# A change to a kernel

A Trainium2 kernel in Tile. Each change is traced through the code before it is run; then its result is given, and at the end why.

## The inputs

From the reference program:

~~~python
D_MODEL = 1024
BATCH = 1
SEQ = 512
DEPTH = 2
CHUNK = 64
HEAD_DIM = 64
N_MIX_HEADS = D_MODEL // HEAD_DIM
MEM_HEADS = 4
SELF_HEADS = N_MIX_HEADS - MEM_HEADS
SWA_KV_HEADS = 3
SWA_GROUP = SELF_HEADS // SWA_KV_HEADS
WINDOW = 128
WINDOW_CHUNKS = WINDOW // CHUNK
ROT_DIM = HEAD_DIM // 4
ROT_HALF = ROT_DIM // 2
ROPE_THETA = 500000.0
FOX_BLOCK = 128
MEM_LEN = 256
D_FF = ((8 * D_MODEL // 3 + 127) // 128) * 128
N_EXPERTS = 8
TOP_K = 2
EXPERT_BLOCK = 128
LN_EPS = 1e-5
NEG = -1e30
ATTN_SCALE = HEAD_DIM ** -0.5
DN_ALPHA = (2.0 * DEPTH) ** 0.25
DN_BETA = (8.0 * DEPTH) ** -0.25
N_SWA_LAYERS = (DEPTH + 1) // 2
N_FOX_LAYERS = DEPTH // 2
SWA_IN = (SELF_HEADS + 2 * SWA_KV_HEADS + MEM_HEADS) * HEAD_DIM
FOX_IN = (3 * SELF_HEADS + MEM_HEADS) * HEAD_DIM + SELF_HEADS
kernel_name = "hybrid_swa_fox_memxattn_deepnorm_moe"
_drawn_inputs = setup_inputs
def setup_inputs(seed: int = 0) -> dict:
    key = jax.random.key(seed)
    ks = jax.random.split(key, 20)
    nrm = jax.random.normal
    f32 = jnp.float32
    x = nrm(ks[0], (BATCH, SEQ, D_MODEL), f32)
    mem = nrm(ks[1], (BATCH, MEM_LEN, D_MODEL), f32)
    offset = jax.random.randint(ks[2], (BATCH, 1), 0, 1 << 16, dtype=jnp.int32)
    positions = offset + jnp.arange(SEQ, dtype=jnp.int32)[None, :]
    sd = D_MODEL ** -0.5
    sf = D_FF ** -0.5
    return {
        "x": x,
        "mem": mem,
        "positions": positions,
        "w_in_swa": nrm(ks[3], (N_SWA_LAYERS, D_MODEL, SWA_IN), f32) * sd,
        "attn_sinks": nrm(ks[4], (N_SWA_LAYERS, SELF_HEADS), f32) * 0.5,
        "w_in_fox": nrm(ks[5], (N_FOX_LAYERS, D_MODEL, FOX_IN), f32) * sd,
        "b_forget": jax.random.uniform(ks[6], (N_FOX_LAYERS, SELF_HEADS), f32, 1.0, 4.0),
        "w_mem_kv": nrm(ks[7], (DEPTH, D_MODEL, 2 * MEM_HEADS * HEAD_DIM), f32) * sd,
        "w_out": nrm(ks[8], (DEPTH, D_MODEL, D_MODEL), f32) * sd * DN_BETA,
        "ln_attn_g": 1.0 + 0.02 * nrm(ks[9], (DEPTH, D_MODEL), f32),
        "ln_attn_b": 0.02 * nrm(ks[10], (DEPTH, D_MODEL), f32),
        "w_ffn_in": nrm(ks[11], (N_SWA_LAYERS, D_MODEL, 2 * D_FF), f32) * sd,
        "w_ffn_out": nrm(ks[12], (N_SWA_LAYERS, D_FF, D_MODEL), f32) * sf * DN_BETA,
        "w_router": nrm(ks[13], (N_FOX_LAYERS, D_MODEL, N_EXPERTS), f32) * sd,
        "b_router": 0.01 * nrm(ks[14], (N_FOX_LAYERS, N_EXPERTS), f32),
        "w_exp_in": nrm(ks[15], (N_FOX_LAYERS, N_EXPERTS, D_MODEL, 2 * D_FF), f32) * sd,
        "w_exp_out": nrm(ks[16], (N_FOX_LAYERS, N_EXPERTS, D_FF, D_MODEL), f32) * sf * DN_BETA,
        "ln_ffn_g": 1.0 + 0.02 * nrm(ks[17], (DEPTH, D_MODEL), f32),
        "ln_ffn_b": 0.02 * nrm(ks[18], (DEPTH, D_MODEL), f32),
    }
def setup_inputs(seed=0):
    import zlib
    import numpy as np
    out = dict(_drawn_inputs(seed))
    spreads = {}
    factors = {'attn_sinks': 39.954, 'b_router': 3.446}
    for name, (base, spread) in spreads.items():
        noise = np.random.default_rng([zlib.crc32(name.encode()), seed]).standard_normal(out[name].shape)
        drawn = base * np.exp(spread * noise) if base else spread * noise
        out[name] = __import__('jax').numpy.asarray(drawn.astype(out[name].dtype))
    for name, factor in factors.items():
        out[name] = (out[name] * factor).astype(out[name].dtype)
    return out
~~~

## The kernel

This version passes the check below. Parts that the changes do not touch are left out, as marked.

~~~python
import math
from contextlib import ExitStack
import concourse.bass as bass
import concourse.tile as tile
from concourse import mybir
from concourse._compat import with_exitstack
FT = mybir.dt.float32
BF = mybir.dt.bfloat16
FH = mybir.dt.float16
I32 = mybir.dt.int32
AF = mybir.ActivationFunctionType
OP = mybir.AluOpType
AX = mybir.AxisListType
PSUM = bass.MemoryType.PSUM
D = 1024
S = 512
NT = S // 128
KD = D // 128
FF = 2816
KF = FF // 128
HD = 64
NH = 12
MH = 4
ML = 256
NEXP = 8
ALPHA = 4.0 ** 0.25
EPS = 1e-5
NEG = -1e30
INV_FREQ = [1.0, 0.1939227432012558, 0.03760603070259094, 0.007292664609849453,
            0.0014142135623842478, 0.00027424818836152554, 5.3182957344688475e-05, 1.0313385246263351e-05]
TWO_PI = 2.0 * math.pi
C1 = 6.28125
C2 = 1015.0 / 524288.0
C3 = TWO_PI - C1 - C2
PI_F = 3.1415925
MAGIC = 12582912.0
SW = 256.0
SX = 4.0
SM = 16.0
SA = 16.0
SQ = 8.0
SV = 8.0
SP = 4096.0
SG = 32768.0
DS = 1.0 / (SX * SW)
CS = HD ** -0.5 / (SQ * SQ)
CHUNK = 2096
PIECE = 1048
CAP = [156, 128, 148, 130, 140, 136, 168, 128]
TURN = [0, 6, 2, 5, 3, 4, 1, 7]
NDEEP = 4
LAST = NEXP - 1
CMAX = max(CAP)
FAR = 4096.0
NRAW = 3
PN = 2
KEEP = 1
PRE = 4
LDV = 2
NQK = 3
ORDS, ORDX = "WFSOTMLN", "wFSTMNLO"
SWAF = "k0+20 k1+21 k2+22 k3+23 00 10 01 11 02 12 - 03 13 - o o o o o"
FOXC = "vv vv q k hh h h - hh h h - hh h h - h h h h h h h h - - o o o oo -"
# ... lines 64 to 69 stand in the diff
GROUPS = ((0, 1024), (1024, 1024), (2048, 768))
class Weights:
    only = 0
    def __init__(self, nc, raw, hl):
        self.nc, self.raw, self.hl = nc, raw, hl
        self.first, self.chunks = [0], []
        self.dma, self.cut, self.hcut, self.hpos = 0, 0, 0, 0
        self.wait = []
        self.done = 0
        self.deep, self.more = None, 0
        self.from_ = 1 << 30
        self.piece = PIECE
        self.shut = True
    def widen(self, pool, n):
        self.deep, self.more = pool, n
    def add(self, *parts):
        for src, n in parts:
            assert n <= CHUNK
            self.chunks.append([src, n, None, None])
        self.first.append(len(self.chunks))
        return len(self.first) - 2
    def load(self):
        while self.dma < len(self.chunks):
            i = self.dma - self.from_
            if i >= 0 and self.shut:
                return
            pool, back = self.raw, NRAW
            if i >= NRAW:
                if self.deep is None:
                    return
                ring = NRAW + self.more
                pool = self.raw if i % ring < NRAW else self.deep
                back = ring
            if self.dma >= self.cut + back:
                return
            c = self.chunks[self.dma]
            t = c[2] = pool.tile([128, CHUNK], FT, name="raw", bufs=NRAW if pool is self.raw else self.more)
            src = c[0]() if callable(c[0]) else c[0]
            self.nc.sync.dma_start(split_like(t[:, :c[1]], src), src)
            self.dma += 1
            if self.only == self.dma:
                return
    def load_n(self, n):
        self.only = self.dma + n
        self.load()
        self.only = 0
    def upper(self, force):
        if self.hcut >= len(self.chunks):
            return False
        c = self.chunks[self.hcut]
        if c[3] is None:
            if self.hcut - NHL >= self.done:
                assert not force
                return False
            c[3] = [self.hl.tile([128, CHUNK], FH, name=n) for n in ("wh", "wl")]
        if c[2] is None:
            self.load()
            if c[2] is None:
                assert not force
                return False
        t, (h, l) = c[2], c[3]
        p, e = self.hpos, min(self.hpos + self.piece, c[1])
        self.nc.scalar.activation(h[:, p:e], t[:, p:e], AF.Copy, scale=SW)
        self.wait.append((t[:, p:e], h[:, p:e], l[:, p:e], e == c[1]))
        self.hpos = e
        if e == c[1]:
            self.hcut, self.hpos = self.hcut + 1, 0
        return True
    def lower(self):
        src, h, l, end = self.wait.pop(0)
        self.nc.vector.scalar_tensor_tensor(l, src, SW, h, op0=OP.mult, op1=OP.subtract)
        if end:
            self.cut += 1
            self.load()
    def tick(self, n=1, force=False):
        for _ in range(n):
            new = self.upper(force)
            if self.wait and (len(self.wait) > LAG or not new):
                self.lower()
    def need(self, i):
# ... lines 150 to 182 left out
def trunk_kernel(ctx, tc, x, mem, positions, w_in_swa, attn_sinks, w_in_fox, b_forget, w_mem_kv, w_out,
# ... lines 184 to 187 left out
    rawp = ctx.enter_context(tc.tile_pool(name="rawp", bufs=NRAW))
# ... lines 189 to 193 left out
    ps = ctx.enter_context(tc.tile_pool(name="ps", bufs=1, space=PSUM))
    ctx.enter_context(tc.manual_schedule())
    def bank(name="A"):
        return ps.tile([128, 512], FT, name="bk", tag="A", bufs=4)
    def bank2():
        return ps.tile([128, 2, 512], FT, name="bk2", tag="S", bufs=2)
# ... lines 200 to 210 left out
    W = Weights(nc, rawp, hlp)
# ... lines 212 to 256 left out
    W.from_ = len(W.chunks)
# ... lines 258 to 260 left out
    for s in range(NEXP):
        u_ei.append([add_exp(s, 0, *[((k, k + 2), (c, c + n)) for k in range(0, KD, 2)])
                     for c0, n in GROUPS for c in (c0, FF + c0)])
        if s < LAST:
# ... lines 265 to 321 left out
        R["before"] = base.tile([128, 128], BF, name="before")
        nc.vector.tensor_scalar(R["before"], jp, 0.0, None, op0=OP.is_gt)
# ... lines 324 to 334 left out
    def transposed(src, dst, t, before=lambda q: None):
# ... lines 336 to 453 left out
    def att_trans(it):
# ... lines 455 to 459 left out
        for j0 in range(0, nh * nkb, 4):
            n = min(4, nh * nkb - j0)
            b = bank().rearrange("p (k n) -> p k n", n=128)
            for j in range(n):
                hh, kb = divmod(j0 + j, nkb)
                nc.tensor.transpose(b[:, j, :], it["P"][:, hh, kb * 128:(kb + 1) * 128], identf)
            o = (slice(None), slice(j0, j0 + n))
# ... lines 467 to 486 left out
    class Att:
# ... lines 488 to 491 left out
        def step(self, it=None, fill=()):
# ... lines 493 to 506 left out
            if b:
                todo["T"] = lambda: lows.extend(att_trans(b))
# ... lines 509 to 647 left out
    W.piece = 512
# ... lines 649 to 662 left out
    W.piece = PIECE
# ... lines 664 to 1007 left out
    crow, room, full, spare, turn, first, before, ones, wr, br = [
        R[n] for n in ("crow", "room", "full", "spare", "turn", "first", "before", "ones", "wr", "br")]
# ... lines 1010 to 1047 left out
    def turn1(t):
        pT[t] = op.tile([128, 2, KD, 128], FH, name="P", bufs=3)
        transposed(xtok[:, t, :], (pT[t][:, 0], pT[t][:, 1]), 0, lambda q: pair(t, q))
# ... lines 1051 to 1064 left out
        W.shut = False
# ... lines 1066 to 1070 left out
                                 start=i == 0, stop=i == t)
        c = slice(t0, t1)
        cross(posm[:, c], posm[:, c],
              pb[:, 32 + t0 * NEXP:32 + t1 * NEXP].rearrange("p (t e) -> p t e", e=NEXP), OP.add)
    def first_list(t0, t1):
        n = t1 - t0
        own = small.tile([128, NT, NEXP], FT, name="own")[:, :n]
        cross(own, posm[:, t0:t1], oh0[:, None, :].to_broadcast([128, n, NEXP]), OP.mult)
        nc.vector.tensor_reduce(pos0[:, t0:t1], own, axis=AX.X, op=OP.add)
        for t in range(t0, t1):
            nc.vector.tensor_scalar(oh_[0][:, t, :CAP[0]], iota_c[:, :CAP[0]], pos0[:, t:t + 1], None, op0=OP.is_equal)
    C0 = CAP[0]
    CM = min(C0, 128)
    xe_out = []
    def choose(js, ts):
        for j in js:
            i, k = divmod(j, KD)
            for t in ts:
                v = rows_of(i, t)[:, k // 4, k % 4 * 128:k % 4 * 128 + 128]
                o = xe_out[i][:, k // 4, k % 4 * CM:k % 4 * CM + CM]
                nc.tensor.matmul(o, v, oh_[0][:, t, :CM], start=k % 4 == 0 and t == 0, stop=t == NT - 1,
                                 skip_group_check=True)
                if C0 > CM:
                    o = xe_out[2][:, j * (C0 - CM):(j + 1) * (C0 - CM)]
                    nc.tensor.matmul(o, v, oh_[0][:, t, CM:C0], start=j == 0 and t == 0, stop=t == NT - 1,
                                     skip_group_check=True)
    def chosen_to(XA, i, parts, f):
        for q in parts:
            if q < 2:
                o, v = XA[i][:, 4 * q:4 * q + 4, :CM], xe_out[i][:, q, :4 * CM]
            elif C0 > CM:
                n = KD * (C0 - CM)
                o, v = XA[i][:, :, CM:C0], xe_out[2][:, i * n:i * n + n]
            else:
                continue
            f(o, v.rearrange("p (k c) -> p k c", k=o.shape[1]))
    oh_ = []
    def aside(t, h, k):
        if (t, h, k) == (2, 0, 3):
            route(0)
        if (t, h, k) == (3, 0, 3):
            route(1)
            ranks(0, 2, *rank_tmp())
        if (t, h, k) == (3, 0, 5):
            turn1(2)
        if (t, h, k) == (3, 1, 3):
            route(2)
            ranks(2, 3, *rank_tmp())
        if (t, h, k) == (3, 1, 11):
            oh_.append(op.tile([128, NT, CMAX], FH, name="PTh", bufs=2))
            pb3 = bank()
            choice(pb3)
            places_of(0, 3, pb3)
        if (t, h, k) == (3, 1, 15):
            xe_out.extend([bank2(), bank2(), bank()])
    def fox_all():
        yield from mem_items(Qm, KM1, VM1, op, 6)
        for p in range(4):
            yield from fox_items(p)
        for pair in zip(fox_items(4), fox_items(5)):
            yield from pair
        yield from (None,) * 3
    def fox_fills(n):
        for ch in n:
            if ch == "v":
                yield v_fill(vs.pop(0))
            if ch == "h":
                p, h, w = order.pop(0)
                yield qk_fill(p, w, 256 * h, 256 * h + 256)
            if ch in "qk":
                for h in range(2):
                    order.remove((0, h, int(ch == "k")))
                yield qk_fill(0, int(ch == "k"))
            if ch == "o":
                yield lambda: out_half(u_o1, mixT, gb1, *out_left.pop(0), turn1, aside)
    out_left = [(t, h) for t in range(NT) for h in range(2)]
    gb1 = ln_load(op, ln_attn_g[1], ln_attn_b[1])
    order = [(p, h, w) for p in range(4) for h in range(2) for w in (1, 0)]
    order += [(p, h, w) for h in range(2) for p in (4, 5) for w in (1, 0)]
    for it, n in zip(fox_all(), FOXC.split(), strict=True):
        att.step(it, list(fox_fills(n)))
    assert not order and not vs
    finish(u_o1, mixT, gb1, out_left, turn1, aside)
    first_list(0, NT - 1)
    turn1(NT - 1)
    choose(range(0, 8), range(3))
    pb = bank()
    route(NT - 1, pb)
    for _ in range(4):
        W.upper(True)
    choose(range(8, 2 * KD), range(3))
    ranks(NT - 1, NT, *rank_tmp())
    places_of(NT - 1, NT, pb)
    first_list(NT - 1, NT)
    for i in range(NT):
        nc.tensor.matmul(pb[:, 64:64 + NEXP], ones, selb[:, i, :], start=i == 0, stop=i == NT - 1)
    choose(range(2 * KD), [NT - 1])
    fo.close()
    mix1.close()
    cx.close()
    deepx, dp = phase("rawd")
    W.widen(dp, NDEEP)
    W.load_n(PRE)
    mex, me = phase("moe")
    def small_t(name, shape, dt=FT):
        return me.tile(shape, dt, name=name)
    g4 = small_t("g4", V4)
    posS = small_t("posS", V3)
    XE = {}
    def blocks(s):
        return [(r, min(128, CAP[s] - r)) for r in range(0, CAP[s], 128)]
    def places(pool, col, c):
        oh = pool.tile([128, NT, CMAX], FH, name="oh", bufs=2)
        for t in range(NT):
            nc.vector.tensor_scalar(oh[:, t, :c], iota_c[:, :c], col(t), None, op0=OP.is_equal)
        return oh
    def fetch(pool, oh, n, rows_too=True):
        b = bank()
        idx = pool.tile([128, 2], I32, name="idx", bufs=2)
        to = pool.tile([128, 2], I32, name="to", bufs=2)
        rows = []
        for r, m in n:
            i = r // 128
            for t in range(NT):
                nc.tensor.matmul(b[:m, 2 * i:2 * i + 2], oh[:, t, r:r + m], tid[:, t, :], start=t == 0,
                                 stop=t == NT - 1)
        for r, m in n:
            i = r // 128
            if not rows_too:
                break
            nc.vector.tensor_copy(idx[:m, i:i + 1], b[:m, 2 * i:2 * i + 1])
            g = pool.tile([128, D], FT, name=f"xg{i}")
            nc.gpsimd.indirect_dma_start(out=g[:m, :], out_offset=None, in_=x2d,
                                         in_offset=bass.IndirectOffsetOnAxis(ap=idx[:m, i:i + 1], axis=0))
            rows.append(g)
        sums_at(pool, b, n, to)
        return rows, b, idx, to
    def sums_at(pool, b, n, to):
        w = pool.tile([128, 2], FT, name="tow", bufs=2)
        for r, m in n:
            i = r // 128
            nc.vector.scalar_tensor_tensor(w[:m, i:i + 1], b[:m, 2 * i + 1:2 * i + 2], 1.0, spare[:m, i:i + 1],
                                           op0=OP.subtract, op1=OP.mult)
            nc.vector.tensor_add(to[:m, i:i + 1], w[:m, i:i + 1], b[:m, 2 * i:2 * i + 1])
    def add_rows(y, to, i, m):
        nc.gpsimd.indirect_dma_start(out=total, out_offset=bass.IndirectOffsetOnAxis(ap=to[:m, i:i + 1], axis=0),
                                     in_=y[:m, :], in_offset=None, compute_op=OP.add)
    def flip(rows, n, xe):
        for (r, m), g in zip(n, rows):
            for q in range(2):
                b = bank().rearrange("p (k n) -> p k n", n=128)
                for k in range(4):
                    nc.tensor.transpose(b[:, k, :m], g[:m, (4 * q + k) * 128:(4 * q + k + 1) * 128],
                                        identf[:m, :m])
                o = (slice(None), slice(4 * q, 4 * q + 4), slice(r, r + m))
                high(xe[0][o], b[:, :, :m], SX)
                low(xe[1][o], b[:, :, :m], SX, xe[0][o])
    def gate_pair(pool, C, w, xe, act, i, tick, nj=2):
        wh, wl = w
        b = bank2()
        for jj in range(nj):
            f = slice(jj * 128, jj * 128 + 128)
            for s in range(2):
                for k in range(KD):
                    mm3(b[:, jj, s * C:s * C + C], wh[:, s, k, f], wl[:, s, k, f], xe[0][:, k, :C], xe[1][:, k, :C],
                        k == 0, k == KD - 1)
                tick()
        b = b[:, :nj]
        sa = pool.tile([128, 4, CMAX], FT, name="sa", bufs=nj)[:, :nj]
        j = slice(nj * i, nj * i + nj)
        def first():
            nc.scalar.activation(sa[:, :, :C], b[:, :, :C], AF.Silu, scale=DS)
        def second():
            nc.vector.scalar_tensor_tensor(sa[:, :, :C], b[:, :, C:2 * C], DS * SA, sa[:, :, :C], op0=OP.mult,
                                           op1=OP.mult)
        def third():
            high(act[0][:, j, :C], sa[:, :, :C])
        def fourth():
            low(act[1][:, j, :C], sa[:, :, :C], 1.0, act[0][:, j, :C])
        return first, second, third, fourth
    def down_group(C, w, act, acc, k0, kn, tick):
        wh, wl = w
        for d in range(4):
            f = slice(d * 128, d * 128 + 128)
            o = acc[d // 2][:, (d % 2) * C:(d % 2) * C + C]
            for k in range(kn):
                kk = k0 + k
                first = kk == 0 and d % 2 == 0
                lastk = kk == KF - 1
                nc.tensor.matmul(o, wh[:, k, f], act[0][:, kk, :C], start=first, stop=False, skip_group_check=True)
                nc.tensor.matmul(o, wh[:, k, f], act[1][:, kk, :C], start=False, stop=False, skip_group_check=True)
                nc.tensor.matmul(o, wl[:, k, f], act[0][:, kk, :C], start=False, stop=lastk, skip_group_check=True)
            tick()
    def blocks_of(C, u, n, c0, nb, xe, b, tick, passes=(0, 1, 2)):
        for kk in range(0, KD, 2):
            a = W.first[u] + kk // 2
            wh = W.need_high(a) if 2 not in passes else W.need(a)[0]
            wl = None if 2 not in passes else W.need(a)[1]
            for f in range(nb):
                o = b[:, f // 2, (f % 2) * C:(f % 2) * C + C]
                for k in (kk, kk + 1):
                    c = (k - kk) * n + c0 + f * 128
                    for p in passes:
                        w = (wl if p == 2 else wh)[:, c:c + 128]
                        nc.tensor.matmul(o, w, xe[p == 1][:, k, :C], start=p == 0 and k == 0 and f % 2 == 0,
                                         stop=p == 2 and k == KD - 1, skip_group_check=True)
            if nb == 4 or kk % 4:
                tick()
            if c0 + nb * 128 == n and 2 in passes:
                W.free(u, kk // 2 + 1)
    def quad(C, b, up, sa, act, j0, nb):
        v = b[:, :nb // 2, :2 * C].rearrange("p a (f c) -> p a f c", c=C)
        sv = sa[:, :nb, :C].rearrange("p (a f) c -> p a f c", f=2)
        j = slice(j0, j0 + nb)
        if not up:
            return [lambda: nc.scalar.activation(sv, v, AF.Silu, scale=DS)]
        return [lambda: nc.vector.scalar_tensor_tensor(sv, v, DS * SA, sv, op0=OP.mult, op1=OP.mult),
                lambda: high(act[0][:, j, :C], sa[:, :nb, :C]),
                lambda: nc.gpsimd.tensor_sub(act[1][:, j, :C], sa[:, :nb, :C], act[0][:, j, :C])]
    def down_wide(C, u, act, acc, k0, kn, tick):
        wh, wl = unit(u, D)
        for j in range(0, kn, 2):
            for d in range(KD):
                c = slice(d * 128, d * 128 + 128)
                o = acc[d // 2][:, (d % 2) * C:(d % 2) * C + C]
                for k in (j, j + 1):
                    kk = k0 + k
                    first = kk == 0 and d % 2 == 0
                    nc.tensor.matmul(o, wh[:, k, c], act[0][:, kk, :C], start=first, stop=False, skip_group_check=True)
                    nc.tensor.matmul(o, wh[:, k, c], act[1][:, kk, :C], start=False, stop=False, skip_group_check=True)
                    nc.tensor.matmul(o, wl[:, k, c], act[0][:, kk, :C], start=False, stop=kk == KF - 1,
                                     skip_group_check=True)
                if d % 4 == 3:
                    tick()
            if j + 2 < kn:
                W.free(u, j // 2 + 1)
    def rows_out(s, C, acc, g, to):
        yt = mx.tile([128, KD, CMAX], FT, name="yt")
        def lift(q):
            nc.scalar.activation(yt[:, 2 * q:2 * q + 2, :C], acc[q][:, :2 * C].rearrange("p (d c) -> p d c", c=C),
                                 AF.Copy, scale=1.0 / (SA * SW * SG))
        def turn_back(r, m, h, yr):
            i, c = r // 128, slice(512 * h, 512 * h + 512)
            b = bank()
            for d in range(4):
                nc.tensor.transpose(b[:m, d * 128:(d + 1) * 128], yt[:, 4 * h + d, r:r + m], identf)
            nc.scalar.activation(yr[:m, c], b[:m, :], AF.Identity, scale=g[:m, i:i + 1])
            if s == LAST - 1:
# ... lines 1319 to 1325 stand in the diff
        return steps
    def join(x, m, c, b, g, st):
        nc.vector.scalar_tensor_tensor(x[:m, c], b[:m, :], g, x[:m, c], op0=OP.mult, op1=OP.add)
        nc.vector.bn_stats(st, x[:m, c])
    def down_direct(C, w, act, acc, k0, kn, tick, cols=((0, 512),), between=None):
        wh, wl = w
        for c0, c1 in cols:
            o, c = (acc[0][:C, c0:c1] if len(acc) == 1 else acc[c0 // 256][:C, :256]), slice(c0, c1)
            for k in range(kn):
                kk = k0 + k
                a, b = act[0][:, kk, :C], act[1][:, kk, :C]
                nc.tensor.matmul(o, a, wh[:, k, c], start=kk == 0, stop=False, skip_group_check=True)
                nc.tensor.matmul(o, a, wl[:, k, c], start=False, stop=False, skip_group_check=True)
                nc.tensor.matmul(o, b, wh[:, k, c], start=False, stop=kk == KF - 1, skip_group_check=True)
                if k % 2:
                    tick()
            if between:
                between(c0, c1)
    def down_rows(pool, C, n, acc, put):
        yt = pool.tile([128, 4, CMAX], FT, name="yt")
        for q in range(2):
            nc.scalar.activation(yt[:, 2 * q:2 * q + 2, :C],
                                 acc[q][:, :2 * C].rearrange("p (d c) -> p d c", c=C), AF.Copy, scale=1.0 / (SA * SW))
        def later():
            for r, m in n:
                b = bank()
                for d in range(4):
                    nc.tensor.transpose(b[:m, d * 128:(d + 1) * 128], yt[:, d, r:r + m], identf)
                put(r, m, b)
        return later
    V2 = [128, NEXP, NEXP]
    a2, b2, c2 = small_t("a2", V2), small_t("b2", V2), small_t("c2", V2)
    cnt, key, slot, cntS, nits, cum8 = [small_t(n, [128, NEXP]) for n in ("cnt", "key", "slot", "cntS", "nits", "cum8")]
    ose = small_t("ose", V2)
    more = small_t("more", [128, NEXP, NT])
    toti = small_t("toti", [128, 1], I32)
    def look(o, m, v, tmp):
        cross(tmp, m, v[:, None, :].to_broadcast(V2), OP.mult)
        nc.vector.tensor_reduce(o, tmp, axis=AX.X, op=OP.add)
    top = small_t("top", [128, NEXP])
    over = small_t("over", [128, NEXP, NT])
    tot = small_t("tot", [128, 1])
    def beyond():
        nc.vector.max(out=top, in_=key)
        cross(over, top[:, :, None].to_broadcast([128, NEXP, NT]), full, OP.is_gt)
        nc.vector.tensor_reduce(tot, over.rearrange("p a b -> p (a b)"), axis=AX.X, op=OP.add)
        nc.vector.tensor_copy(toti, tot)
    def order_of():
        nc.vector.scalar_tensor_tensor(key, oh0, FAR * NEXP, first, op0=OP.mult, op1=OP.add)
        nc.vector.scalar_tensor_tensor(key, pb[:, 64:64 + NEXP], float(NEXP), key, op0=OP.mult, op1=OP.add)
        nc.vector.tensor_copy(cnt, pb[:, 64:64 + NEXP])
        cross(a2, key[:, None, :].to_broadcast(V2), key[:, :, None].to_broadcast(V2), OP.is_gt)
        nc.vector.tensor_reduce(slot, a2, axis=AX.X, op=OP.add)
        cross(ose, slot[:, None, :].to_broadcast(V2), turn[:, :, None].to_broadcast(V2), OP.is_equal)
        look(cntS, ose, cnt, b2)
        cross(more, cntS[:, :, None].to_broadcast([128, NEXP, NT]), room, OP.is_gt)
    def lower(o, v):
        nc.vector.tensor_scalar(o, v, SX, None, op0=OP.mult)
    XE[0] = XA
    chosen_to(XA, 0, range(3), lambda o, v: high(o, v, SX))
    chosen_to(XA, 1, range(2), lower)
    chosen_to(XA, 1, range(2, 3), lambda o, v: high(o, v, SX))
    xTx.close()
    eidf = small_t("eidf", [128, NEXP])
    eid = small_t("eid", [128, NEXP], I32)
    sel = [small_t("sel1", V3), small_t("sel2", V3)]
    t3 = small_t("t3", V3)
    pr = small_t("pr", [128, 8, NT])
    gt = small_t("gt", [128, 6, NT])
    gateE = small_t("gateE", V3)
    gateS = small_t("gateS", V3)
    parts = small_t("parts", [128, NT, NEXP, 3], FH)
    def chosen(o, i, v):
        cross(t3, sel[i], v, OP.mult)
        nc.vector.tensor_reduce(o, t3, axis=AX.X, op=OP.add)
    def lists():
        look(eidf, ose, iota8, a2)
        nc.vector.tensor_copy(eid, eidf)
        cross(g4, ose[:, None, :, :].to_broadcast(V4), posm[:, :, None, :].to_broadcast(V4), OP.mult)
        nc.vector.tensor_reduce(posS, g4, axis=AX.X, op=OP.add)
# ... lines 1406 to 1445 left out
    W.piece = PIECE
# ... lines 1447 to 1449 left out
    pend, calm = [], []
    def late_work():
        while pend:
            pend.pop(0)()
    def tick():
        if pend:
            pend.pop(0)()
        if calm:
            next(chores, None)
        W.tick(1 if W.hcut >= W.done + LEAD else 2)
    X = {}
    st6 = small_t("st6", [128, 2, 12])
    st7 = small_t("st7", [128, 24])
    def own_gates(s, oh, b):
        g = me.tile([128, 2], FT, name="gown", bufs=2)
        for r, m in blocks(s):
            i = r // 128
            o = b[:m, 8 + 3 * i:11 + 3 * i]
            for t in range(NT):
                nc.tensor.matmul(o, oh[:, t, r:r + m], parts[:, t, s, :], start=t == 0, stop=t == NT - 1)
        for r, m in blocks(s):
            i = r // 128
            o = b[:m, 8 + 3 * i:11 + 3 * i]
            nc.vector.tensor_reduce(g[:m, i:i + 1], o, axis=AX.X, op=OP.add)
        return g
    def residual(s, rows):
        X[s] = [me.tile([128, D], FT, name="x6"), rows[1]] if len(rows) > 1 else [rows[0]]
        for (r, m), x, o in zip(blocks(s), X[s], rows):
            nc.scalar.activation(x[:m, :], o[:m, :], AF.Copy, scale=ALPHA)
    def sums_of(s, idx):
        for i, (r, m) in enumerate(blocks(s)):
            nc.gpsimd.indirect_dma_start(out=X[s][i][:m, :], out_offset=None, in_=total,
                                         in_offset=bass.IndirectOffsetOnAxis(ap=idx[:m, i:i + 1], axis=0),
                                         compute_op=OP.add)
    def rows_done(s, i, st, to):
        m = blocks(s)[i][1]
        norm_rows(X[s][i][:m, :], st[:m, :], 1.0, gbx, m)
        nc.gpsimd.indirect_dma_start(out=out[0], out_offset=bass.IndirectOffsetOnAxis(ap=to[:m, i:i + 1], axis=0),
                                     in_=X[s][i][:m, :], in_offset=None, bounds_check=S - 1, oob_is_err=False)
    def token_sums(t):
        nc.gpsimd.dma_start(xtok[:, t, :], total[t * 128:(t + 1) * 128, :], accum_op=OP.add)
    mvs = small_t("mvs", [128, NT, 2])
    lnw = small_t("lnw4", [128, 4, NT])
    def stats(t):
        st = small.tile([128, 12], FT, name="st")
        for h in range(2):
            nc.vector.bn_stats(st[:, 6 * h:6 * h + 6], xtok[:, t, 512 * h:512 * h + 512])
        nc.vector.bn_aggr(mvs[:, t, :], st)
    def norm_out(t, gb):
        centred(xtok[:, t, :], mvs[:, t, 0:1], lnw[:, 3, t:t + 1], gb, 128)
        nc.scalar.dma_start(out[0, t * 128:(t + 1) * 128, :], xtok[:, t, :])
    jobs = {}
    def at(s, i, f):
        jobs.setdefault((s, i), []).append(f)
    L6 = LAST - 1
    at(L6 - 1, 9, lambda: residual(L6, rows))
    at(L6, 5, lambda: sums_of(L6, at_[L6][0]))
    for t in range(NT):
        at(L6, 5, lambda t=t: token_sums(t))
        at(L6, 7 if t < 2 else 8, lambda t=t: stats(t))
        at(L6, 10 + t, lambda t=t: norm_out(t, gbx))
    at(L6, 9, lambda: inverse(lnw, mvs[:, :, 1], 1.0))
    at(L6, 9, lambda: residual(LAST, rows))
    for i in range(len(blocks(L6))):
        at(LAST, 11 + i, lambda i=i: rows_done(L6, i, st6[:, i, :], at_[L6][1]))
    g7 = small_t("g7", [128, 1])
    at(LAST, 2, lambda: nc.vector.tensor_scalar(g7[:CAP[LAST]], G[LAST][:CAP[LAST], 0:1],
                                              1.0 / (SA * SW * SG), None, op0=OP.mult))
    at(LAST, 4, lambda: sums_of(LAST, at_[LAST][0]))
    at_, G = {}, {}
    yl = xtok[:, 0, :]
    for s in range(NEXP):
        C = CAP[s]
        act = [mx.tile([128, KF, CMAX], FH, name=f"act{i}", bufs=1) for i in range(2)]
        halves_of = [(u_ei[s][2 * g + up], n, c, min(4, (n - c) // 128), up, (c0 + c) // 128)
                     for g, (c0, n) in enumerate(GROUPS) for up in range(2) for c in range(0, n, 512)]
        sas = {}
        for i, (u, n, c, nb, up, j0) in enumerate(halves_of):
            if not up:
                sas[j0] = mx.tile([128, 4, CMAX], FT, name="sa", bufs=2)
            if (s, i) == (0, 0):
                ahead = [bank2(), bank2()]
                for v, b in zip(halves_of[:2], ahead):
                    blocks_of(C, *v[:4], XE[s], b, lambda: None, (0, 1))
            if s == 0 and i < 2:
                b = ahead[i]
                blocks_of(C, u, n, c, nb, XE[s], b, tick, (2,))
            else:
                b = bank2()
                blocks_of(C, u, n, c, nb, XE[s], b, tick)
            pend.extend(quad(C, b, up, sas[j0], act, j0, nb))
            if (s, i) == (0, 3):
                calm.append(True)
            if (s, i) == (0, 9):
                G[0] = own_gates(0, oh0_, bank())
            if (s, i) == (0, 2):
                oh0_ = places(me, lambda t: pos0[:, t:t + 1], CAP[0])
            if (s, i) == (0, 3):
                _, _, *at_[0] = fetch(me, oh0_, blocks(0), False)
            if s + 1 < NEXP:
                if i == 2:
                    oh = places(me, lambda t: posS[:, t, s + 1:s + 2], CAP[s + 1])
                if i == 4:
                    rows, _, *at_[s + 1] = fetch(me, oh, blocks(s + 1))
                if i == (6 if s else 10):
                    G[s + 1] = own_gates(s + 1, oh, bank())
                if i == 8:
                    ready(s + 1, rows)
            for f in jobs.get((s, i), ()) if i < 11 else ():
                f()
        if s < LAST:
            acc = [bank() for _ in range(4)]
            for gi, u in enumerate(u_eo[s]):
                kn = min(4, KF - 4 * gi)
                down_wide(C, u, act, acc, 4 * gi, kn, tick)
                W.free(u)
                for f in jobs.get((s, 11 + gi), ()):
                    f()
            pend.extend(rows_out(s, C, acc, G[s], at_[s][1]))
        else:
            for gi, u in enumerate(u_eo[s]):
                h, (k0, kn) = gi // 3, KG[gi % 3]
                if k0 == 0:
                    acc = [bank() for _ in range(1 + h)]
                last = k0 + kn == KF
                def rest(c0, c1, acc=acc, h=h):
                    for q in range(c0, c1, 256):
                        c, i = slice(512 * h + q, 512 * h + q + 256), 2 * h + q // 256
                        v = acc[1][:, :256] if h and q else acc[0][:, q:q + 256]
                        pend.append(lambda c=c, i=i, v=v: (join(X[s][0], C, c, v, g7[:C, :], st7[:C, 6 * i:6 * i + 6]),
                                                           nc.scalar.activation(yl[:C, c], v[:C], AF.Identity, scale=g7[:C])))
                    if h:
                        late_work()
                down_direct(C, unit(u, 512), act, acc, k0, kn, tick, ((0, 256), (256, 512)) if h else ((0, 512),),
                            rest if last else None)
                W.free(u)
                for f in jobs.get((s, 11 + gi), ()):
                    f()
    late_work()
    rows_done(LAST, 0, st7, at_[LAST][1])
    mxx.close()
    nit = nc.values_load(toti[0:1, 0:1], min_val=0, max_val=NEXP * NT,
                         skip_runtime_bounds_check_because="a count of blocks, at most four for each expert")
    lx, lp = phase("over")
    with tc.If(nit > 0, preferred_fallthrough_block=False):
        C = CAP[LAST]
        itc = lp.tile([128, 1], FT, name="itc")
        nc.gpsimd.memset(itc, 0.0)
        add_rows(yl, at_[LAST][1], 0, C)
        with tc.For_i(0, nit) as _:
            z = lp.tile([128, 8, NEXP], FT, name="z")
            nc.vector.tensor_reduce(nits, more, axis=AX.X, op=OP.add)
            look(cum8, upto8, nits, c2)
            nc.vector.tensor_scalar(z[:, 0], cum8, itc, None, op0=OP.is_le)
            nc.vector.tensor_reduce(z[:, 1, 0:1], z[:, 0], axis=AX.X, op=OP.add)
            nc.vector.tensor_scalar(z[:, 2], iota8, z[:, 1, 0:1], None, op0=OP.is_equal)
            nc.vector.tensor_sub(z[:, 3], cum8, nits)
            cross(z[:, 3], z[:, 3], z[:, 2], OP.mult)
            nc.vector.tensor_reduce(z[:, 1, 1:2], z[:, 3], axis=AX.X, op=OP.add)
            nc.vector.tensor_sub(z[:, 1, 1:2], itc, z[:, 1, 1:2])
            cross(z[:, 4], crow, z[:, 2], OP.mult)
            nc.vector.tensor_reduce(z[:, 1, 2:3], z[:, 4], axis=AX.X, op=OP.add)
            nc.vector.scalar_tensor_tensor(z[:, 1, 2:3], z[:, 1, 1:2], 128.0, z[:, 1, 2:3], op0=OP.mult, op1=OP.add)
            cross(z[:, 5], eidf, z[:, 2], OP.mult)
            nc.vector.tensor_reduce(z[:, 1, 3:4], z[:, 5], axis=AX.X, op=OP.add)
            ei = lp.tile([128, 2], I32, name="ei")
            nc.vector.tensor_copy(ei[:, 0:1], z[:, 1, 3:4])
            nc.vector.tensor_scalar(z[:, 6], iota8, z[:, 1, 3:4], None, op0=OP.is_equal)
            nc.vector.tensor_scalar(itc, itc, 1.0, None, op0=OP.add)
            pc = lp.tile([128, NT, NEXP], FT, name="pc")
            pq = lp.tile([128, NT], FT, name="pq")
            cross(pc, posS, wide(z[:, 2]), OP.mult)
            nc.vector.tensor_reduce(pq, pc, axis=AX.X, op=OP.add)
            nc.vector.tensor_scalar(pq, pq, z[:, 1, 2:3], None, op0=OP.subtract)
            gq = lp.tile([128, NT], FT, name="gq")
            cross(pc, gateE, wide(z[:, 6]), OP.mult)
            nc.vector.tensor_reduce(gq, pc, axis=AX.X, op=OP.add)
            er = nc.sync.value_load(ei[0:1, 0:1], min_val=0, max_val=NEXP - 1)
            n = [(0, 128)]
            xe = [lp.tile([128, KD, 128], FH, name=f"xe{i}") for i in range(2)]
            act = [lp.tile([128, KF, 128], FH, name=f"act{i}") for i in range(2)]
            oh = places(lp, lambda t: pq[:, t:t + 1], 128)
            rows, b, _, to = fetch(lp, oh, n)
            flip(rows, n, xe)
            ohf = lp.tile([128, NT, 128], FT, name="yrow")
            nc.vector.tensor_copy(ohf, oh[:, :, :128])
            for t in range(NT):
                nc.tensor.matmul(b[:, 8:9], ohf[:, t, :], gq[:, t:t + 1], start=t == 0, stop=t == NT - 1)
            gr = lp.tile([128, 1], FT, name="gr")
            nc.vector.tensor_copy(gr, b[:, 8:9])
            def here(srcs):
                h, l = [hlp.tile([128, CHUNK], FH, name=v) for v in ("wh", "wl")]
                r = rawp.tile([128, CHUNK], FT, name="raw", bufs=NRAW)
# ... lines 1643 to 1699 left out
~~~

## The check

Each version is built for the chip and then run in the instruction-level simulator with its race detector on. The run must end, and the outputs must be finite and agree with the reference within bounds. A version can fail by a data race, a semaphore race, a deadlock, NaN or inf, wrong values, a read of memory that it has not written, or a refusal by the build. The simulator fills memory that was never written with NaN and refuses most reads of bytes that still belong to an earlier tile. Tile gives a tile its slot at its first write; tiles of one tag take their slots in the order in which the code first writes them, while other ready work may be reordered; a deadlock over slots is found when the kernel is built.

## Change 1, to the kernel above

~~~diff
--- before.py
+++ after.py
@@ -64,6 +64,7 @@
 BO = "m0mm1m23"
 NHL = 7
 LAG = 1
+REST = 3
 LEAD = 6
 QUADS = KF // 4
 KG = ((0, 8), (8, 7), (15, 7))
@@ -1319,7 +1320,7 @@
                 join(X[s][i], m, c, b, g[:m, i:i + 1], st6[:m, i, 6 * h:6 * h + 6])
             if h:
                 add_rows(yr, to, i, m)
-        steps = [lambda: (lift(0), lift(1)), lambda: (lift(2), lift(3))]
+        steps = [lambda: (lift(0), lift(1)), lambda: (lift(2), lift(3))] + [lambda: None] * REST
         for r, m in blocks(s):
             yr = mx.tile([128, D], FT, name="yr", bufs=2)
             steps += [lambda r=r, m=m, h=h, yr=yr: turn_back(r, m, h, yr) for h in range(2)]
~~~

### Trace

1. Hunk 1 adds the constant `REST = 3`; nothing printed uses that name otherwise. Hunk 2 puts three `lambda: None` entries into `steps` in `rows_out`, between the two `lift` steps and the `turn_back` steps. No tile, shape or index changes. What changes is the position of later entries in the list `pend`, and so the place in program order where readers of tag "S" (`bank2`, bufs=2) and tag "A" (`bank`, bufs=4) are issued.

2. Do the empty steps do anything by themselves? `tick` does `pend.pop(0)()`, one entry per call. An empty lambda issues no instruction but consumes one tick. No operand has to be checked for legality.

3. Is `pend` empty when `rows_out` is appended? `down_wide` ticks when `d % 4 == 3`, which is twice per pair of k. Groups have kn = 4, 4, 4, 4, 4, 2, so there are 5*4 + 2 = 22 ticks. The last gate/up blocks leave only a few entries, at most 3 per block, so the list is empty by then. Nothing after `down_wide` ticks before the next expert's first `blocks_of`.

4. Length of the list for s=0: CAP[0] = 156, so `blocks` gives two blocks, (0,128) and (128,28). Before the change there were 2 + 4 = 6 entries. After it there are 2 + 3 + 4 = 9: lift, lift, none, none, none, tb(0,h0), tb(0,h1), tb(1,h0), tb(1,h1).

5. Expert s=1 by hand. `halves_of` has i=0 and i=1 as the gate halves of the first group, each with nb=4. `blocks_of` ticks after each kk in 0, 2, 4, 6, which is 4 ticks.
 - i=0: `b0 = bank2()`, matmuls; pops lift, lift, none, none. Left: none and four tb. Then `quad` appends Q0, the Silu that reads b0. Six entries.
 - i=1: `b1 = bank2()`, matmuls; pops none, tb, tb, tb. Left: tb(1,h1), Q0. Q1 is appended.
 - i=2: `b2 = bank2()`; its first matmul is issued before any tick.

6. Does b2 have a slot? Tag "S" has bufs=2, held by b0 and b1. b2 takes a slot at its first write, which needs every access of b0 to be over. The reader of b0 is Q0, `nc.scalar.activation(sv, v, AF.Silu, scale=DS)`, still in `pend`. Before the change, 6 entries minus 4, plus Q0, left 3, and the four ticks of i=1 drained them. Q0 was therefore issued before b2.

7. Could Q0 simply arrive later on ScalarE and release b0? After i=2's kk=0 matmuls the tick pops tb(1,h1). It issues `nc.tensor.transpose(b[:m, ...], yt..., identf)` on TensorE behind those matmuls, then `nc.scalar.activation(yr[:m, c], b[:m, :], AF.Identity, ...)` on ScalarE. Q0 is popped at the following tick and sits behind that activation. The PSUM page of the Trainium skill states that ScalarE is strict FIFO and that matmuls start and complete in program order.

8. The cycle: i=2's first matmul waits for Q0 to release b0; Q0 stands behind the Identity activation of tb(1,h1); that activation waits for its transposes; those stand behind i=2's matmul. Can the order be altered? `ctx.enter_context(tc.manual_schedule())` is in force, so the instructions keep the written order. The cycle closes on itself.

9. Remaining places. The `acc` banks of tag "A" are still read by the two lifts, popped first, before `turn_back` calls `bank()`; that order holds. For one-block experts, such as s=1 with CAP 128, there are 7 entries: 7 - 4 + Q0 = 4, drained by i=1, so these would get through. The s=0 case comes earlier. `sa` and `yr` keep their issue order, and the scatter of `add_rows` for s=0 to s=5 moves later by only a few ticks, well ahead of the total reads at s=6, i=5.

10. The fault is certain on the written order: three spare ticks push the first PSUM reader of expert 1 past the third `bank2`. The forecast is a slot deadlock found when the kernel is built, ahead of any numerical effect.

Verdict before the run: it deadlocks (chance of passing: 5 in 100).

### Result

The version deadlocked.

~~~text
DeadlockException: Deadlock detected!
Tile bk2_11282 (needed by I-11283, InstMatmult from kernel.py::1276) is waiting for a slot of tag 'S' of pool 'ps' (bufs=2); all of that tag's slots are held by bk2_11032, bk2_11145.
Tile raw_11322 (needed by I-11323, InstDMACopy from kernel.py::109) is waiting for a slot of tag 'raw' (without tag= or offset=, a tile's tag is its name) of pool 'rawp' (bufs=3); all of that tag's slots are held by raw_10886, raw_11242, raw_11280.
If the tiles on a line above must be live at the same time, raise bufs= for their tag or give some of them another tag.
  line 1697, in kernel: with tile.TileContext(nc) as tc:
~~~

## Trying a fix

Steps 4 to 8 already found it: bk2_11032 and bk2_11145 are b0 and b1, and I-11283 at line 1276 is the first matmul of b2. The raw_11322 line is likely a consequence. Eight ticks precede b2, so with seven entries from `rows_out` Q0 is still popped before b2; for two blocks that means one rest.

~~~diff
--- before.py
+++ after.py
@@ -1321,5 +1321,6 @@
             if h:
                 add_rows(yr, to, i, m)
-        steps = [lambda: (lift(0), lift(1)), lambda: (lift(2), lift(3))] + [lambda: None] * REST
+        steps = [lambda: (lift(0), lift(1)), lambda: (lift(2), lift(3))]
+        steps += [lambda: None] * (REST - 2 * (len(blocks(s)) - 1))
         for r, m in blocks(s):
             yr = mx.tile([128, D], FT, name="yr", bufs=2)
~~~

Either block count now gives seven entries: 2 + 1 + 4 or 2 + 3 + 2. Q0 becomes the eighth pop, at the last tick of i=1 and before the first write of b2; Q1 is popped in i=2, before b3. All `add_rows` calls stay ahead of the jobs and tile reuse from i=4 on. There is no spare tick left, and a second wait behind the raw line is possible but unlikely, since the weight order is unchanged. Chance of passing: 93 in 100.

The patched version passed the check.

The run confirms that with seven entries from either block count the build ends and the check passes; it was not run on a chip. The patch cures the fault for the check and adds no order. It gives up part of the change: of the seven experts that reach `rows_out`, only s=1, with one block, keeps three rests, and the other six keep one. No run tested those two cases apart. No other printed place needs mending.

## Why change 1 failed

The rule that decides the case is the code's bufs=2 for tag "S" together with the written order: the Silu that frees a `bank2` tile must not stand on ScalarE behind an activation that waits for transposes written behind the first matmul of the third such tile. It comes from the kernel, and the build holds the kernel to it. Before the change, the two-block list had six entries and the Silu was the seventh of eight pops, one tick to spare.

On a chip. The build stops while the instructions are being ordered, so no program exists and nothing reaches a chip.

The trace in hindsight. The forecast was right. Steps 4 to 6 decided it, and their counts hold on recount; 22 ticks in `down_wide` also holds, as does 4 for one-block experts. Step 8 rested on a reading of what `manual_schedule()` does to the written order; the result fits it. The result settles that the third `bank2` is where the build stops. The trace did not predict the `raw` wait, and the patched version, which leaves the weight loads alone, built without it. No second fault showed.

To carry over. When entries are added to a queue that is drained a fixed number per tick, recount for the longest case how many ticks pass before the entry that reads a PSUM tile, and compare that with where the code next writes a tile of the same tag beyond its bufs.
